# A change to a kernel

A Trainium2 kernel in Tile. Each change is traced through the code before it is run; then its result is given, and at the end why.

## The inputs

From the reference program:

~~~python
D_MODEL = 1024
BATCH = 1
SEQ = 512
DEPTH = 2
N_MIXERS = 4
EPS = 1e-6
D_FF = 2816
REL_BUCKETS = 32
REL_MAX_DIST = 2048
REL_HEADS = 8
A_HEADS = 8
A_HEAD_DIM = D_MODEL // A_HEADS
IDX_HEADS = 8
IDX_DIM = 64
TOPK_MAX = 256
Q_BLOCK = 128
A_SPLITS = (D_MODEL, 2 * D_MODEL, 3 * D_MODEL,
            3 * D_MODEL + IDX_HEADS * IDX_DIM,
            3 * D_MODEL + IDX_HEADS * IDX_DIM + IDX_DIM)
A_IN = 3 * D_MODEL + IDX_HEADS * IDX_DIM + IDX_DIM + IDX_HEADS
B_CHUNK = 128
B_HALF = 3 * D_MODEL
B_GROUPS = 8
C_KERNEL = 31
D_PAIRS = ((128, 1), (512, 4), (2048, 16))
D_NGROUPS = len(D_PAIRS)
D_HEADS = 8
D_HEAD_DIM = 64
D_BLOCK = 128
D_SPAN = D_BLOCK * max(dil for _, dil in D_PAIRS)
D_IN = 3 * D_NGROUPS * D_HEADS * D_HEAD_DIM
D_OUT = D_HEADS * D_HEAD_DIM
kernel_name = "hybrid_interleaved_dsa_gmlp_conv_dilated"
_drawn_inputs = setup_inputs
def setup_inputs(seed: int = 0) -> dict:
    key = jax.random.key(seed)
    ks = jax.random.split(key, 32)
    nrm = lambda k, shape, s: jax.random.normal(k, shape, jnp.float32) * s
    nA, nB, nC, nD = n_uses(0), n_uses(1), n_uses(2), n_uses(3)
    D = D_MODEL
    return {
        "x": nrm(ks[0], (BATCH, SEQ, D), 1.0),
        "norm_g": 1.0 + nrm(ks[1], (DEPTH, 3, D), 0.05),
        "final_g": 1.0 + nrm(ks[2], (D,), 0.05),
        "ffn_w_in": nrm(ks[3], (DEPTH, 2, D, 2 * D_FF), D ** -0.5),
        "ffn_w_out": nrm(ks[4], (DEPTH, 2, D_FF, D), D_FF ** -0.5),
        "rel_table": nrm(ks[5], (REL_BUCKETS, REL_HEADS), 0.5),
        "a_w_in": nrm(ks[6], (nA, D, A_IN), D ** -0.5),
        "a_w_out": nrm(ks[7], (nA, D, D), D ** -0.5),
        "b_w_in": nrm(ks[8], (nB, D, 2 * B_HALF), D ** -0.5),
        "b_b_in": nrm(ks[9], (nB, 2 * B_HALF), 0.02),
        "b_ln_g": 1.0 + nrm(ks[10], (nB, B_HALF), 0.05),
        "b_ln_b": nrm(ks[11], (nB, B_HALF), 0.02),
        "b_w_sp": nrm(ks[12], (nB, B_GROUPS, B_CHUNK, B_CHUNK), B_CHUNK ** -0.5),
        "b_b_sp": 1.0 + nrm(ks[13], (nB, B_GROUPS, B_CHUNK), 0.05),
        "b_w_out": nrm(ks[14], (nB, B_HALF, D), B_HALF ** -0.5),
        "c_w_pw1": nrm(ks[15], (nC, D, 2 * D), D ** -0.5),
        "c_b_pw1": nrm(ks[16], (nC, 2 * D), 0.02),
        "c_w_dw": nrm(ks[17], (nC, C_KERNEL, D), C_KERNEL ** -0.5),
        "c_b_dw": nrm(ks[18], (nC, D), 0.02),
        "c_ln_g": 1.0 + nrm(ks[19], (nC, D), 0.05),
        "c_ln_b": nrm(ks[20], (nC, D), 0.02),
        "c_w_pw2": nrm(ks[21], (nC, D, D), D ** -0.5),
        "c_b_pw2": nrm(ks[22], (nC, D), 0.02),
        "d_w_in": nrm(ks[23], (nD, D, D_IN), D ** -0.5),
        "d_w_out": nrm(ks[24], (nD, D_OUT, D), D_OUT ** -0.5),
    }
def setup_inputs(seed=0):
    import zlib
    import numpy as np
    out = dict(_drawn_inputs(seed))
    spreads = {}
    factors = {'b_b_in': 3.843, 'b_ln_g': 3.371, 'b_ln_b': 8.0, 'b_b_sp': 3.186}
    for name, (base, spread) in spreads.items():
        noise = np.random.default_rng([zlib.crc32(name.encode()), seed]).standard_normal(out[name].shape)
        drawn = base * np.exp(spread * noise) if base else spread * noise
        out[name] = __import__('jax').numpy.asarray(drawn.astype(out[name].dtype))
    for name, factor in factors.items():
        out[name] = (out[name] * factor).astype(out[name].dtype)
    return out
~~~

## The kernel

This version passes the check below. Parts that the changes do not touch are left out, as marked.

~~~python
import itertools
import math
from contextlib import ExitStack
import numpy as np
import concourse.bass as bass
import concourse.tile as tile
from concourse import mybir
from concourse.masks import make_identity
from concourse._compat import with_exitstack
F32 = mybir.dt.float32
F32R = mybir.dt.float32r
I32 = mybir.dt.int32
AF = mybir.ActivationFunctionType
ALU = mybir.AluOpType
PSUM = bass.MemoryType.PSUM
P = 128
D = 1024
S = 512
KD = D // P
NT = S // P
DFF = 2816
EPS = 1e-6
HEADS = 8
IDX_HEADS = 8
IDX_DIM = 64
TOPK = 128
BUCKETS = 32
MAX_DIST = 2048
BH = 3072
NBH = BH // P
GROUPS = 8
GT = NBH // GROUPS
MAGIC = float(0x5F3759DF)
NOT_CAUSAL = -3.0e38
TAKEN = -3.3e38
MASKED = -3.0e38
LOAD = 8
HALF = S // 2
PLAIN = 4
CHUNKS = (2, 4, 3)
FFN_PLAN = "P" * 8 + "SS" + "P" * 8 + "SSSS" + "P" * 8 + "SSS" + "P" * 6
PLAN = FFN_PLAN + "P" * 37 + FFN_PLAN + FFN_PLAN + "P" * 72 + FFN_PLAN + "P" * 6
N_LOADS = sum(4 if k == "S" else 1 for k in PLAN)
N_PIECES = N_LOADS * LOAD
TBW = 640
class WeightStream:
    RINGS = {"raw": 4, "r22": 2, "w": 3, "x": 2}
    FORMS = 7
    def __init__(self, nc, pool, dram):
        self.nc, self.pool, self.dram = nc, pool, dram
        self.spool = None
# ... lines 52 to 66 left out
        self.current, self.at_unit, self.at = -1, -1, LOAD
# ... lines 68 to 71 left out
    def _free(self, ring, below):
        used, n = self.used[ring], self.RINGS[ring]
        return len(used) < n or used[-n] < below
    def _load_to(self, n, between=None):
        while self.loaded < min(n, N_LOADS):
# ... lines 77 to 80 left out
            if ring == "r22":
                t = self.spool.tile([P, LOAD * P], F32, tag="r22", bufs=2, name=f"raw{i}")
            else:
                t = self.pool.tile([P, LOAD * P], F32, tag="raw", bufs=4, name=f"raw{i}")
# ... lines 85 to 94 left out
    def _parts(self, u, ring):
        pool = self.pool if ring == "w" else self.spool
        hi = pool.tile([P, LOAD * P], F32R, tag=ring + "hi", bufs=self.RINGS[ring], name=f"whi{u}")
        lo = pool.tile([P, LOAD * P], F32R, tag=ring + "lo", bufs=self.RINGS[ring], name=f"wlo{u}")
        self.used[ring].append(u)
        self.conv[u] = (hi, lo)
        return hi, lo
    def _split(self, src, hi, lo, s=slice(0, LOAD * P)):
        self.nc.scalar.activation(hi[:, s], src[:, s], AF.Copy)
        self.lo_engine.tensor_tensor(lo[:, s], src[:, s], hi[:, s].bitcast(F32), op=ALU.subtract)
    def start(self, between):
        self._load_to(1, between)
    def first_half(self):
        hi, lo = self._parts(0, "w")
        self._split(self.raw[0], hi, lo, slice(0, LOAD // 2 * P))
        self.converted = 1
    def _prepare(self, u):
# ... lines 112 to 125 left out
        if f in (1, 2):
            t = self.spool.tile([P, LOAD * P], F32, tag="wsum", bufs=2, name=f"wsum{u}")
# ... lines 128 to 158 left out
    def _next(self):
        if self.current < self.at_unit + 1:
            self.current = self.at_unit + 1
        u = self.at_unit = self.current
        if u and self.units[u][0] == "P":
            self._convert_to(u + 1 + min(4, u + 1))
        if self.converted <= u:
            self._convert_to(u + 1)
        assert self.converted > u
        return u
    def ahead(self):
        self.current = self.at_unit + 1
        self._convert_to(self.current + 5)
# ... lines 172 to 184 left out
    def form(self, f, specs):
        assert self.at == LOAD
        u = self._next()
        assert self.units[u][0] == "F" and self.units[u][2] == f
        if f == 0:
            self.specs += specs
        return self.conv[u]
    def background_until(self, done):
        while not done():
            self.background.pop(0)()
@with_exitstack
def tile_trunk(ctx: ExitStack, tc, specs_out, xT, wst, gT, rel, onehot, bu, bv, lng, lnb, wspT, bsp, out):
    nc = tc.nc
    const = ctx.enter_context(tc.tile_pool(name="const", bufs=1))
    wpool = ctx.enter_context(tc.tile_pool(name="wpool", bufs=1))
    small = ctx.enter_context(tc.tile_pool(name="small", bufs=1))
    psum = ctx.enter_context(tc.tile_pool(name="psum", bufs=1, space=PSUM))
    dram = ctx.enter_context(tc.tile_pool(name="dram", bufs=1, space=bass.MemoryType.DRAM))
    ctx.enter_context(tc.manual_schedule())
    counter = [0]
    def uname(s):
        counter[0] += 1
        return f"{s}_{counter[0]}"
    def pad(pool, size):
        pool.tile([P, size // 4], F32, name=uname("pad"))
    W = WeightStream(nc, wpool, wst)
    mm = nc.tensor.matmul
    def bank(tag="acc"):
        return psum.tile([P, 512], F32, tag=tag, bufs=4, name=uname(tag))
    H = [const.tile([P, S], F32, name=f"h{j}") for j in range(KD)]
    pad(const, 480)
    XH = [const.tile([P, S], F32R, name=f"xh{j}") for j in range(KD)]
    XL = [const.tile([P, S], F32R, name=f"xl{j}") for j in range(KD)]
    pad(const, 32)
    pad(small, 32)
    g_sb = const.tile([P, 7, KD], F32, name="g_sb")
    nc.gpsimd.dma_start(g_sb, gT)
    W.start(lambda: nc.sync.dma_start(H[0], xT[0]))
    for j in range(1, KD):
        if j in (2, 4, 6):
            W._load_to(j // 2 + 1)
        nc.sync.dma_start(H[j], xT[j])
    ident = const.tile([P, P], F32, name="ident")
    make_identity(nc, ident)
    ones = const.tile([P, P], F32, name="ones")
    nc.vector.memset(ones, 1.0)
    ones_r = const.tile([P, P], F32R, name="ones_r")
    nc.scalar.activation(ones_r, ones, AF.Copy)
    def rsqrt(v, shape):
        i = small.tile(shape, I32, tag=f"s0_{shape[1]}", bufs=1, name=uname("nwi"))
        t = small.tile(shape, F32, tag=f"s1_{shape[1]}", bufs=1, name=uname("nwt"))
        y = small.tile(shape, F32, tag=f"nwy{shape[1]}", bufs=1, name=uname("nwy"))
        nc.vector.tensor_scalar(i, v.bitcast(I32), 1, None, op0=ALU.logical_shift_right)
        nc.vector.tensor_scalar(y.bitcast(I32), i, -1.0, MAGIC, op0=ALU.mult, op1=ALU.add)
        for _ in range(3):
            nc.vector.tensor_tensor(t, y, y, op=ALU.mult)
            nc.vector.scalar_tensor_tensor(t, t, -0.5, v, op0=ALU.mult, op1=ALU.mult)
            nc.vector.scalar_tensor_tensor(y, t, 1.5, y, op0=ALU.add, op1=ALU.mult)
        return y
    acc = [None]
    def weigh(j, norm):
        g = g_sb[:, norm, j:j + 1]
        nc.scalar.activation(XH[j], H[j], AF.Copy, scale=g)
        nc.vector.scalar_tensor_tensor(XL[j], H[j], g, XH[j].bitcast(F32), op0=ALU.mult, op1=ALU.subtract)
    def square(j, s=slice(0, S), adder=nc.vector):
        if j == 0:
            if s.start == 0:
                acc[0] = small.tile([P, S], F32, tag="acc", bufs=1, name=uname("sqacc"))
            nc.scalar.activation(acc[0][:, s], H[j][:, s], AF.Square)
        else:
            sq = small.tile([P, S], F32, tag="s0_512", bufs=1, name=uname("sq"))
            nc.scalar.activation(sq[:, s], H[j][:, s], AF.Square)
            adder.tensor_tensor(acc[0][:, s], acc[0][:, s], sq[:, s], op=ALU.add)
    def prepare(j, norm):
        weigh(j, norm)
        square(j)
    def token_scale(tag="aux"):
        ah = small.tile([P, S], F32R, tag="s0_512", bufs=1, name=uname("ah"))
        al = small.tile([P, S], F32R, tag="s1_512", bufs=1, name=uname("al"))
        nc.scalar.activation(ah, acc[0], AF.Copy)
        nc.vector.tensor_tensor(al, acc[0], ah.bitcast(F32), op=ALU.subtract)
        ps = bank(tag)
        mm(ps, ones_r, ah, start=True, stop=False)
        mm(ps, ones_r, al, start=False, stop=True)
        v = small.tile([P, S], F32, tag="ms", bufs=1, name=uname("ms"))
        nc.vector.tensor_scalar(v, ps, 1.0 / D, EPS, op0=ALU.mult, op1=ALU.add)
        return rsqrt(v, [P, S])
    def as_columns(rb):
        ps = bank("aux")
        for t in range(NT):
            nc.tensor.transpose(ps[:, t * P:(t + 1) * P], rb[:, t * P:(t + 1) * P], ident)
        c = small.tile([P, NT], F32, tag="rcol", bufs=1, name=uname("rcol"))
        nc.vector.tensor_copy(c, ps.rearrange("p (t q) -> p t q", q=P)[:, :, 0])
        return c
    def mul3(ps, w, x, first, last, **kw):
        (wh, wl), (xh, xl) = w, x
        mm(ps, wh, xh, start=first, stop=False, **kw)
        mm(ps, wh, xl, start=False, stop=False, **kw)
        mm(ps, wl, xh, start=False, stop=last, **kw)
    def x_parts(k):
        return XH[k], XL[k]
    def group(banks, cols, K, spec, parts=x_parts, hooks={}, stop=True):
        for k in range(K):
            for ps, c in zip(banks, cols):
                mul3(ps, W.take(spec(k, c)), parts(k), k == 0, stop and k == K - 1)
            if k in hooks:
                hooks[k]()
        if K in hooks:
            hooks[K]()
    def single(ps, c, K, spec, parts=x_parts):
        for k in range(K):
            mul3(ps, W.take(spec(k, c)), parts(k), k == 0, k == K - 1)
    def split(src, hi, lo):
        nc.scalar.activation(hi, src, AF.Copy)
        nc.vector.tensor_tensor(lo, src, hi.bitcast(F32), op=ALU.subtract)
    def scale_columns(ps):
        for t in range(NT):
            mm(ps[:, t:t + 1], acc[0][:, t * P:(t + 1) * P], ones[:, :1], start=True, stop=True)
        v = small.tile([P, NT], F32, tag="vcol", bufs=1, name=uname("vcol"))
        nc.vector.tensor_scalar(v, ps[:, :NT], 1.0 / D, EPS, op0=ALU.mult, op1=ALU.add)
        return rsqrt(v, [P, NT])
    def scale_rows(rc, ps):
        for t in range(NT):
            mm(ps[:, t * P:(t + 1) * P], rc[:, t:t + 1].broadcast_to([P, P]), ident, start=True, stop=True)
        rb = small.tile([P, S], F32, tag="nwy512", bufs=1, name=uname("rb"))
        rh = small.tile([P, S], F32, tag="ms", bufs=1, name=uname("rh"))
        nc.scalar.activation(rb, ps, AF.Copy)
        nc.scalar.activation(rh, ps, AF.Copy, scale=0.5)
        return rb, rh
    def ffn(layer, which, norm, finish, begin=None, hooks=None, parts=1):
        NJ = DFF // P
        KP = KD // 2
        n1, n2 = slice(0, HALF), slice(HALF, S)
        with tc.tile_pool(name=uname("ffn"), bufs=1) as fp:
            W.spool = fp
            pad(fp, 352 if begin else 448)
            TH = [fp.tile([P, 4, HALF], F32R, name=uname("th")) for _ in range(KP)]
            TL = [fp.tile([P, 4, HALF], F32R, name=uname("tl")) for _ in range(KP)]
            def gate_tile():
                return fp.tile([P, 2, S], F32, tag="gate", bufs=2, name=uname("gate"))
            def y_tiles():
                return (fp.tile([P, 2, S], F32R, tag="yh", bufs=4, name=uname("yh")),
                        fp.tile([P, 2, S], F32R, tag="yl", bufs=4, name=uname("yl")))
            spare = y_tiles()
            pad(fp, 256)
            if begin:
                begin(spare)
            def temp(name):
                return fp.tile([P, S], F32, tag=name, bufs=1, name=uname(name))
            def sums(kp):
                xg, t = [temp("m1"), temp("m5")], [temp("u2"), temp("u3")]
                for i in range(2):
                    k = 2 * kp + i
                    nc.scalar.activation(xg[i], H[k], AF.Copy, scale=g_sb[:, norm, k:k + 1])
                tt = nc.vector.tensor_tensor
                tt(t[0][:, n1], xg[0][:, n2], xg[0][:, n1], op=ALU.subtract)
                tt(t[0][:, n2], xg[1][:, n2], xg[0][:, n2], op=ALU.subtract)
                tt(t[1][:, n1], xg[1][:, n2], t[0][:, n1], op=ALU.subtract)
                tt(t[1][:, n2], xg[1][:, n1], t[1][:, n1], op=ALU.subtract)
                for i in range(2):
                    split(t[i], *(x[kp][:, 2 * i:2 * i + 2].rearrange("p a b -> p (a b)") for x in (TH, TL)))
            def right(f, kp):
                if f in (0, 3, 5):
                    k, s = ((2 * kp, n1), (2 * kp + 1, n1), (2 * kp + 1, n2))[(0, 3, 5).index(f)]
                    return XH[k][:, s], XL[k][:, s]
                i = {1: 0, 4: 1, 2: 2, 6: 3}[f]
                return TH[kp][:, i], TL[kp][:, i]
            def spec_in(k, c):
                return ("ffn_w_in", (layer, which), k * P, [(0, c * P, P)])
            def spec_pairs(pair):
                return [spec_in(2 * kp + odd, col + pair + p)
                        for odd, col in ((0, 0), (0, NJ), (1, NJ), (1, 0)) for p in range(2) for kp in range(KP)]
            R, Y, later = {}, [], []
            def as_y(g):
                yh, yl = y_tiles()
                flat = "p a b -> p (a b)"
                nc.scalar.activation(yh.rearrange(flat), g.rearrange(flat), AF.Copy)
                later.append(lambda: nc.vector.tensor_tensor(yl.rearrange(flat), g.rearrange(flat),
                                                             yh.rearrange(flat).bitcast(F32), op=ALU.subtract))
                Y.append((yh, yl))
            def step():
                for _ in range(min(1, len(later))):
                    later.pop(0)()
            def flush():
                while later:
                    later.pop(0)()
            def plain_pairs(banks, g, begun=0):
                for i in range(begun, 2):
                    nc.vector.tensor_tensor(g[:, i], banks[2 * i], R["b"], op=ALU.mult)
                nc.scalar.activation(g, g, AF.Silu)
                def up():
                    for i in range(2):
                        nc.vector.tensor_tensor(g[:, i], g[:, i], banks[2 * i + 1], op=ALU.mult)
                later.append(up)
                later.append(lambda: as_y(g))
            def two_pairs(pair, tag, between=()):
                A, B, C = bank(tag), bank(tag), bank(tag)
                g = gate_tile()
                specs = spec_pairs(pair)
                copies = {}
                def product(f, ps, first, last, name=None):
                    wh, wl = W.form(f, specs)
                    for p in range(2):
                        for kp in range(KP):
                            s = slice((p * KP + kp) * P, (p * KP + kp + 1) * P)
                            mul3(ps[:, p * HALF:(p + 1) * HALF], (wh[:, s], wl[:, s]), right(f, kp),
                                 first and kp == 0 and p == 0, last and kp == KP - 1, skip_group_check=True)
                    if name:
                        copy(name, ps)
                    W.ahead()
                def copy(name, ps):
                    copies[name] = temp(name)
                    nc.scalar.activation(copies[name], ps, AF.Copy)
                def halves(x):
                    return x.rearrange("p (q n) -> p q n", n=HALF)
                between = list(between)
                def tick():
                    if between:
                        between.pop(0)()
                    step()
                product(0, A, True, True, "m1")
                tick()
                product(1, C, True, True, "m5")
                tick()
                product(2, A, False, True, "u2")
                tick()
                product(3, B, True, True)
                nc.vector.tensor_tensor(g[:, :, n1], halves(B), halves(copies["m1"]), op=ALU.add)
                tick()
                product(4, A, False, True, "u3")
                nc.vector.tensor_tensor(copies["u3"], copies["u3"], copies["m5"], op=ALU.add)
                tick()
                product(5, C, False, True)
                nc.vector.tensor_tensor(g[:, :, n2], halves(C), halves(copies["u2"]), op=ALU.add)
                nc.vector.tensor_tensor(g, g, R["b"].unsqueeze(1).broadcast_to([P, 2, S]), op=ALU.mult)
                tick()
                product(6, A, False, True)
                flush()
                def up():
                    nc.vector.tensor_tensor(g[:, :, n1], g[:, :, n1], halves(A), op=ALU.mult)
                    nc.vector.tensor_tensor(g[:, :, n2], g[:, :, n2], halves(copies["u3"]), op=ALU.mult)
                later.append(lambda: nc.scalar.activation(g, g, AF.Silu))
                later.append(up)
                later.append(lambda: as_y(g))
            def scale():
                R["ps"] = R.get("ps") or bank("aux")
                R["c"] = scale_columns(R["ps"])
            def spread():
                R["b"], R["h"] = scale_rows(R["c"], R["ps"])
            def hook(k):
                if hooks:
                    hooks[k]()
                elif k in (3, 5):
                    (scale if k == 3 else spread)()
                if k > 4 and not hooks:
                    sums(k - 5)
            banks = [bank() for _ in range(4)]
            group(banks, [0, NJ, 1, NJ + 1], KD, spec_in, hooks={k: lambda k=k: hook(k) for k in range(KD)})
            g = [gate_tile() for _ in range(2)]
            rest = [bank("aux") for _ in range(2)]
            if not hooks:
                plain_pairs(banks, g[0])
            else:
                R["ps"] = bank("aux")
            single(rest[0], 2, KD, spec_in)
            sums(0) if hooks else sums(3)
            step()
            single(rest[1], NJ + 2, KD, spec_in)
            if hooks:
                scale()
                sums(1)
            step()
            rest.append(bank("aux"))
            single(rest[2], 3, KD, spec_in)
            if hooks:
                spread()
                nc.vector.tensor_tensor(g[1][:, 0], rest[0], R["b"], op=ALU.mult)
                plain_pairs(banks, g[0])
                sums(2)
            step()
            rest.append(bank("aux"))
            single(rest[3], NJ + 3, KD, spec_in)
            if hooks:
                sums(3)
            flush()
            done, n_dp = 0, 0
            for ci, dps in enumerate(CHUNKS):
                p0 = done
# ... lines 473 to 476 left out
                    done += PLAIN
                for i in range(dps):
                    pair = PLAIN + 2 * n_dp
                    between = ()
                    if n_dp == 0:
                        between = [lambda: plain_pairs(rest, g[1], 1 if hooks else 0)]
                    two_pairs(pair, "aux" if n_dp % 2 else "acc", between)
                    n_dp += 1
                flush()
                n_k = done - p0
                tag0 = "aux" if n_dp % 2 else "acc"
                tag1 = "acc" if n_dp % 2 else "aux"
                def spec_out(k, c, p0=p0):
                    return ("ffn_w_out", (layer, which), (p0 + k) * P, [(0, c * P, P)])
                end = ci == len(CHUNKS) - 1
                if end:
                    W.spool = None
                n = S // (parts if end else 1)
                for at in range(0, S, n):
                    s = slice(at, at + n)
                    def y_parts(k):
                        return Y[k // 2][0][:, k % 2, s], Y[k // 2][1][:, k % 2, s]
                    def add(j, ps):
                        t = gate_tile()[:, 0]
                        nc.vector.tensor_tensor(t[:, s], ps[:, s], R["h"][:, s], op=ALU.mult)
                        nc.vector.tensor_tensor(H[j][:, s], H[j][:, s], t[:, s], op=ALU.add)
                        if end:
                            finish(j, s)
                    first = [bank(tag0) for _ in range(4)]
                    group([ps[:, s] for ps in first], range(4), n_k, spec_out, y_parts)
                    for j in range(4):
                        add(j, first[j])
                    for j in range(4, KD):
                        ps = bank(tag1)
                        single(ps[:, s], j, n_k, spec_out, y_parts)
                        add(j, ps)
    def load_table(oh_sb):
        rel_sb = bp.tile([BUCKETS, HEADS], F32, name="rel_sb")
        nc.gpsimd.dma_start(rel_sb, rel)
        nc.gpsimd.dma_start(oh_sb, onehot)
        return rel_sb, oh_sb
    def bias_rows(rel_sb, oh_sb, oh):
        rows = bp.tile([HEADS, TBW], F32, name="rows")
        rh = bp.tile([BUCKETS, HEADS], F32R, name="rh")
        rl = bp.tile([BUCKETS, HEADS], F32R, name="rl")
        nc.scalar.activation(oh, oh_sb, AF.Copy)
        split(rel_sb, rh, rl)
        for s in (slice(0, TBW // 2), slice(TBW // 2, TBW)):
            ps = bank("aux")
            mm(ps[:HEADS, :TBW // 2], rh, oh[:, s], start=True, stop=False)
            mm(ps[:HEADS, :TBW // 2], rl, oh[:, s], start=False, stop=True)
            nc.vector.tensor_copy(rows[:, s], ps[:HEADS, :TBW // 2])
        d = dram.tile([HEADS, P, TBW], F32, name="dist")
        nc.gpsimd.dma_start(d, rows.unsqueeze(1).broadcast_to([HEADS, P, TBW]))
        return d
    def mixer_a(dist, next_norm):
        QI0 = 3 * D
        KI0 = QI0 + IDX_HEADS * IDX_DIM
        WI0 = KI0 + IDX_DIM
        def spec_a(k, c):
            if c == "kw":
                return ("a_w_in", (0,), k * P, [(0, KI0, IDX_DIM), (IDX_DIM, WI0, IDX_HEADS)])
            return ("a_w_in", (0,), k * P, [(0, c, P)])
        with ExitStack() as stack:
            ap = stack.enter_context(tc.tile_pool(name="mixa", bufs=1))
            V = [ap.tile([P, D], F32, name=f"v{t}") for t in range(NT)]
            score = {b: ap.tile([P, (b + 1) * P], F32, name=f"score{b}") for b in range(1, NT)}
            pad(ap, 288)
            rq = ap.tile([P, NT], F32, name="rq")
            caus = ap.tile([P, P], F32, name="caus")
            nc.gpsimd.memset(caus, 0.0)
            nc.gpsimd.affine_select(out=caus, in_=caus, compare_op=ALU.is_ge, fill=MASKED, base=0,
                                    pattern=[[-1, P]], channel_multiplier=1)
            mask = {0: caus}
            R = {}
            def scale():
                R["b"] = token_scale("acc")
            kw = bank()
            pq = [bank("aux") for _ in range(4)]
            group([kw] + pq, ["kw"] + [QI0 + P * i for i in range(4)], KD, spec_a, hooks={1: scale})
            rb = R["b"]
            QK = {}
            def projections(heads, tag):
                for h in heads:
                    for which in range(2):
                        ps = bank(tag)
                        for k in range(KD):
                            mul3(ps, W.take(spec_a(k, which * D + h * P)), x_parts(k), k == 0, k == KD - 1)
                            yield
                        t = ap.tile([P, S], F32, tag="qk", bufs=12, name=uname("qk"))
                        if which:
                            nc.vector.tensor_tensor(t, ps, rb, op=ALU.mult)
                        else:
                            nc.scalar.activation(t, ps, AF.Copy)
                        QK[h, which] = t
            def max8(b, m):
                m[0] = ap.tile([P, 8], F32, tag="m8", bufs=4, name=uname("m8"))
                nc.vector.max(m[0], score[b])
            def replace8(b, m):
                nc.vector.match_replace(out=score[b], in_to_replace=m[0], in_values=score[b], imm_value=TAKEN)
            def to_mask(b):
                nc.vector.tensor_scalar(score[b], score[b], (TAKEN + NOT_CAUSAL) / 2, MASKED,
                                        op0=ALU.is_gt, op1=ALU.mult)
                mask[b] = score[b]
            def top_k(b):
                m = [None]
                return [lambda: max8(b, m), lambda: replace8(b, m)] * (TOPK // 8) + [lambda: to_mask(b)]
            def interleave(a, b):
                pairs = [f for ab in zip(a, b) for f in ab]
                n = min(len(a), len(b))
                return pairs + a[n:] + b[n:]
            with tc.tile_pool(name="mixai", bufs=1) as ip:
                ki = ip.tile([P, S], F32, name="ki")
                kh = ip.tile([P, S], F32R, name="kh")
                kl = ip.tile([P, S], F32R, name="kl")
                wiT = ip.tile([IDX_DIM + IDX_HEADS, S], F32, name="wiT")
                wi = ip.tile([P, NT, IDX_HEADS], F32, name="wi")
                lo, hi = slice(0, IDX_DIM), slice(IDX_DIM, P)
                wr = slice(IDX_DIM, IDX_DIM + IDX_HEADS)
                nc.vector.tensor_copy(wiT[wr], kw[wr])
                nc.vector.tensor_tensor(ki[lo], kw[lo], rb[lo], op=ALU.mult)
                nc.scalar.activation(ki[hi], ki[lo], AF.Copy)
# ... lines 599 to 601 left out
                for h in range(IDX_HEADS):
                    a, b = (lo, hi) if h % 2 == 0 else (hi, lo)
                    t = ip.tile([P, S], F32R, name=f"qs{h}")
# ... lines 605 to 622 left out
                def score_one(b, h):
# ... lines 624 to 629 left out
                    rl = ip.tile([P, S], F32, tag="rl", bufs=3, name=uname("rl"))
# ... lines 631 to 660 left out
            vp = stack.enter_context(tc.tile_pool(name="mixav", bufs=1))
            pad(vp, 352)
            O = {}
            first = []
            def spec_o(k, c):
                return ("a_w_out", (0,), k * P, [(0, c * P, P)])
            def out_first():
                first.extend(bank() for _ in range(4))
                for k in range(HEADS - 1):
                    while k not in O:
                        yield
                    for j in range(3):
                        mul3(first[j], W.take(spec_o(k, j)), O[k], k == 0, False)
                        yield
            fill = itertools.chain(projections(range(4, HEADS), "acc"), out_first())
            def filler(n):
                for _ in range(n):
                    next(fill, None)
            prob, tb, turned = {}, {}, {}
            def load_bias(h):
                t = vp.tile([P, S], F32, tag="tb", bufs=3, name=uname("tb"))
                nc.gpsimd.dma_start(t, bass.AP(tensor=dist.tensor, offset=dist.offset + h * P * TBW + P - 1,
                                               ap=[[TBW - 1, P], [1, S]]))
                tb[h] = t
            def logits(h, b):
# ... lines 686 to 688 left out
                lg = vp.tile([P, S], F32, tag="lg", bufs=2, name=uname("lg"))
                pr = vp.tile([P, S], F32, tag="pr", bufs=5, name=uname("pr"))
                st = vp.tile([P, 4], F32, tag="st", bufs=5, name=uname("st"))
# ... lines 692 to 699 left out
            def normalize(h, b):
                n = (b + 1) * P
                pr, st = prob[h, b]
                nc.vector.reciprocal(st[:, 3:4], st[:, 2:3])
                nc.vector.tensor_scalar(pr[:, :n], pr[:, :n], st[:, 3:4], None, op0=ALU.mult)
            def turn(h, b):
                n = (b + 1) * P
                pr, _ = prob.pop((h, b))
                ps = bank("aux")
                for j in range(b + 1):
                    nc.tensor.transpose(ps[:, j * P:(j + 1) * P], pr[:, j * P:(j + 1) * P], ident)
                pT = vp.tile([P, S], F32, tag="pT", bufs=2, name=uname("pT"))
                nc.scalar.activation(pT[:, :n], ps[:, :n], AF.Copy)
                turned[h, b] = pT
            po = [None]
            def values(h, b):
                if b == 0:
                    po[0] = first[3] if first else bank()
                pT = turned.pop((h, b))
                for j in range(b + 1):
                    mm(po[0][:, b * P:(b + 1) * P], V[j][:, h * P:(h + 1) * P], pT[:, j * P:(j + 1) * P],
                       start=j == 0, stop=j == b)
                if b == NT - 1:
                    oh = vp.tile([P, S], F32R, name=f"oh{h}")
                    ol = vp.tile([P, S], F32R, name=f"ol{h}")
                    split(po[0], oh, ol)
                    O[h] = (oh, ol)
# ... lines 727 to 732 left out
            for i in range(len(blocks) + lag + 1):
# ... lines 734 to 746 left out
                if i == 4:
                    W.pops = 1
            def finish(j, ps):
                nc.vector.tensor_tensor(H[j], ps, H[j], op=ALU.add)
                prepare(j, next_norm)
# ... lines 752 to 760 left out
            for j in range(4, KD):
                ps = bank("aux")
                single(ps, j, HEADS, spec_o, lambda k: O[k])
                finish(j, ps)
    def mixer_b(next_norm):
        with tc.tile_pool(name="mixb", bufs=1) as bp:
            V = [bp.tile([P, BH], F32, name=f"bv{t}") for t in range(NT)]
            wT = bp.tile([P, GROUPS, P], F32, name="wT")
            wsum = bp.tile([P, GROUPS, P], F32, name="wsum")
            bs = bp.tile([P, GROUPS, P], F32, name="bs")
            bu_sb = bp.tile([P, NBH], F32, name="bu_sb")
            lng_sb = bp.tile([P, NBH], F32, name="lng_sb")
            lnb_sb = bp.tile([P, NBH], F32, name="lnb_sb")
            stats = bp.tile([P, NT, 6, 6], F32, name="stats")
            mv = bp.tile([P, NT, 2], F32, name="mv")
            ve = bp.tile([P, NT], F32, name="ve")
            pad(bp, 32)
            R = {}
            with tc.tile_pool(name="mixbv", bufs=1) as vp:
                bias = vp.tile([P, BH], F32, name="bias")
                nc.gpsimd.dma_start(bias, bass.AP(tensor=bv.tensor, offset=bv.offset, ap=[[0, P], [1, BH]]))
                nc.gpsimd.dma_start(wT, wspT)
                nc.gpsimd.dma_start(bs, bass.AP(tensor=bsp.tensor, offset=bsp.offset,
                                                ap=[[0, P], [1, GROUPS * P]]))
                nc.gpsimd.dma_start(bu_sb, bu)
                nc.gpsimd.dma_start(lng_sb, lng)
                nc.gpsimd.dma_start(lnb_sb, lnb)
                nc.gpsimd.affine_select(out=wT, in_=wT, compare_op=ALU.is_ge, fill=0.0, base=0,
                                        pattern=[[0, GROUPS], [1, P]], channel_multiplier=-1)
                for c in range(6):
                    tag = "aux" if c % 2 else "acc"
                    banks = [bank(tag) for _ in range(NT)]
                    for k in range(KD):
                        wh, wl = W.take(*[("b_w_in", (0,), k * P, [(0, BH + c * 512 + i * P, P)]) for i in range(4)])
                        for t in range(NT):
                            xh, xl = XH[k][:, t * P:(t + 1) * P], XL[k][:, t * P:(t + 1) * P]
                            mm(banks[t], xh, wh, start=k == 0, stop=False)
                            mm(banks[t], xl, wh, start=False, stop=False)
                            mm(banks[t], xh, wl, start=False, stop=k == KD - 1)
                        if c == 0 and k == 1:
                            R["b"] = token_scale()
                        if c == 0 and k == KD - 1:
                            R["c"] = as_columns(R["b"])
                        if c == 1 and k == 3:
                            for g2 in range(2):
                                ps = bank("acc")
                                mm(ps, ones, wT.rearrange("p g t -> p (g t)")[:, g2 * 512:(g2 + 1) * 512],
                                   start=True, stop=True)
                                nc.scalar.activation(wsum.rearrange("p g t -> p (g t)")[:, g2 * 512:(g2 + 1) * 512],
                                                     ps, AF.Copy)
                    for t in range(NT):
                        z = vp.tile([P, 512], F32, tag="z", bufs=2, name=uname("z"))
                        sl = slice(c * 512, (c + 1) * 512)
                        nc.vector.scalar_tensor_tensor(z, banks[t], R["c"][:, t:t + 1], bias[:, sl],
                                                       op0=ALU.mult, op1=ALU.add)
                        nc.scalar.activation(V[t][:, sl], z, AF.Gelu_apprx_tanh)
                        nc.vector.bn_stats(stats[:, t, c, :], V[t][:, sl])
            rb = R["b"]
            for t in range(NT):
                nc.vector.bn_aggr(mv[:, t, :], stats[:, t].rearrange("p c s -> p (c s)"))
            nc.vector.tensor_scalar(ve, mv[:, :, 1], EPS, None, op0=ALU.add)
            rs = rsqrt(ve, [P, NT])
            normed = [0]
            def normalize(c, t):
                v = V[t][:, c * 512:(c + 1) * 512]
                nc.vector.tensor_scalar(v, v, mv[:, t, 0:1], rs[:, t:t + 1], op0=ALU.subtract, op1=ALU.mult)
                normed[0] += 1
            W.background += [lambda c=c, t=t: normalize(c, t) for c in range(6) for t in range(NT)]
            CH = 8
            with tc.tile_pool(name="mixbu", bufs=1) as up:
                Y = {}
                def u_part(d):
                    ps = bank("acc")
                    single(ps, d, KD, lambda k, c: ("b_w_in", (0,), k * P, [(0, c * P, P)]))
                    u = up.tile([P, S], F32, tag="u", bufs=3, name=uname("u"))
                    nc.vector.tensor_tensor(u, ps, rb, op=ALU.mult)
                    nc.scalar.activation(u, u, AF.Gelu_apprx_tanh, bias=bu_sb[:, d:d + 1])
                    return u
                def gated(d, u):
# ... lines 840 to 844 left out
                    t1 = up.tile([P, P], F32, tag="t1", bufs=2, name=uname("t1"))
                    nc.vector.scalar_tensor_tensor(t1, wsum[:, g, :], lnb_sb[:, d:d + 1], bs[:, g, :],
                                                   op0=ALU.mult, op1=ALU.add)
                    y = up.tile([P, NT, P], F32, tag="y", bufs=1, name=uname("y"))
                    nc.vector.scalar_tensor_tensor(y, ps.rearrange("p (t q) -> p t q", q=P), lng_sb[:, d:d + 1],
                                                   t1.unsqueeze(1).broadcast_to([P, NT, P]),
                                                   op0=ALU.mult, op1=ALU.add)
                    yf = y.rearrange("p t q -> p (t q)")
                    nc.vector.tensor_tensor(yf, yf, u, op=ALU.mult)
                    yh = up.tile([P, S], F32R, tag="byh", bufs=CH + 1, name=uname("byh"))
                    yl = up.tile([P, S], F32R, tag="byl", bufs=CH + 1, name=uname("byl"))
                    split(yf, yh, yl)
                    Y[d] = (yh, yl)
                def out_part(ch):
                    d0 = ch * CH
                    last = d0 + CH == NBH
                    def spec(k, c):
                        return ("b_w_out", (0,), (d0 + k) * P, [(0, c * P, P)])
                    banks = {j: bank("acc") for j in range(4)} if last else {}
                    if last:
                        group(banks.values(), range(4), CH, spec, lambda k: Y[d0 + k])
                    for j in range(KD):
                        if j not in banks:
                            banks[j] = bank("aux" if last else "acc")
                            single(banks[j], j, CH, spec, lambda k: Y[d0 + k])
                        nc.vector.tensor_tensor(H[j], banks[j], H[j], op=ALU.add)
                        if last:
                            prepare(j, next_norm)
                u, lag = {}, 2
                for d in range(NBH + lag):
                    if d < NBH:
                        u[d] = u_part(d)
                    if d >= lag:
                        gated(d - lag, u.pop(d - lag))
                    if d > lag and (d - lag) % CH == 0:
                        out_part((d - lag) // CH - 1)
                out_part(NBH // CH - 1)
    def into(norm):
        return lambda j, s: prepare(j, norm)
    def behind(k):
        if k + 1 < KD:
            weigh(k + 1, 0)
        square(k)
        if k == 3:
            dist.append(bias_rows(*table))
    W.first_half()
    weigh(0, 0)
    with tc.tile_pool(name="bias", bufs=1) as bp:
        table, dist = [], []
        def begin(spare):
            oh, oh_sb = (t.rearrange("p a b -> p (a b)")[:BUCKETS, :TBW] for t in spare)
            table.extend(load_table(oh_sb.bitcast(F32)))
            table.append(oh)
        ffn(0, 0, 0, into(1), begin, {k: lambda k=k: behind(k) for k in range(KD)})
    mixer_a(dist[0], 2)
    ffn(0, 1, 2, into(3))
    ffn(1, 0, 3, into(4))
    mixer_b(5)
    parts = 2
    nt = NT // parts
    sq = []
    def finish(j, s):
        if j < KD - 1:
            square(j, s)
        else:
            if not sq:
                sq.append(small.tile([P, S], F32, tag="s1_512", bufs=1, name="last_sq"))
            nc.scalar.activation(sq[0][:, s], H[j][:, s], AF.Square)
        nc.scalar.activation(H[j][:, s], H[j][:, s], AF.Copy, scale=g_sb[:, 6, j:j + 1])
        if s.start and j in (4, 5):
            (norm_scale if j == 4 else norm_rest)(slice(0, s.start), False)
    R = {}
    def norm_scale(s, end):
        sums = [bank("aux") for _ in range(nt)]
        for part in (acc[0], sq[0]):
            for t in range(nt):
                at = s.start + t * P
                mm(sums[t][:, :1], part[:, at:at + P], ones[:, :1], start=part is not sq[0], stop=part is sq[0])
        v = small.tile([P, nt], F32, tag="v", bufs=1, name=uname("v"))
        for t in range(nt):
            nc.vector.tensor_scalar(v[:, t:t + 1], sums[t][:, :1], 1.0 / D, EPS, op0=ALU.mult, op1=ALU.add)
        R["c"] = rsqrt(v, [P, nt])
    def norm_rest(s, end):
        rc = R["c"]
        ps = bank("aux")
        for t in range(nt):
            at = s.start + t * P
            mm(ps[:, at:at + P], rc[:, t:t + 1].broadcast_to([P, P]), ident, start=True, stop=True)
        rb = small.tile([P, S], F32, tag="nwy512", bufs=1, name=uname("last_rb"))
        nc.scalar.activation(rb[:, s], ps[:, s], AF.Copy)
        for j in range(KD):
            o = H[j][:, s]
            if end and j not in (0, 3, 6):
                nc.vector.tensor_tensor(o, o, ps[:, s], op=ALU.mult)
            else:
                nc.gpsimd.tensor_tensor(o, o, rb[:, s], op=ALU.mult)
            queue = nc.gpsimd if not end else nc.sync if j % 2 else nc.scalar
            queue.dma_start(out[j, :, s], o)
    ffn(1, 1, 5, finish, parts=parts)
    tail = slice(S - S // parts, S)
    norm_scale(tail, True)
    norm_rest(tail, True)
    assert len(W.specs) == N_PIECES
    specs_out += W.specs
def _buckets():
    m = np.arange(TBW)
    d = np.maximum(S - 1 - m, 0)
    half = BUCKETS // 2
    df = np.maximum(d, 1).astype(np.float32)
    large = half + (np.log(df / np.float32(half)) / np.float32(math.log(MAX_DIST / half))
                    * np.float32(BUCKETS - half)).astype(np.int32)
    b = np.where(d < half, d, np.minimum(large, BUCKETS - 1))
    return (np.arange(BUCKETS)[:, None] == b[None, :]).astype(np.float32)
def kernel(**inputs):
    import concourse.bacc as bacc
# ... lines 960 to 975 left out
    }
    nc = bacc.Bacc("TRN2", target_bir_lowering=False, num_devices=1, dynamic_dma_scratch_size=8192)
    aps = [nc.dram_tensor(f"in_{n}", v.shape, mybir.dt.from_np(v.dtype), kind="ExternalInput").ap()
           for n, v in arrays.items()]
    out = nc.dram_tensor("out_0", (KD, P, S), F32, kind="ExternalOutput").ap()
# ... lines 981 to 992 left out
~~~

## The check

Each version is built for the chip and then run in the instruction-level simulator with its race detector on. The run must end, and the outputs must be finite and agree with the reference within bounds. A version can fail by a data race, a semaphore race, a deadlock, NaN or inf, wrong values, a read of memory that it has not written, or a refusal by the build. The simulator fills memory that was never written with NaN and refuses most reads of bytes that still belong to an earlier tile. Tile gives a tile its slot at its first write; tiles of one tag take their slots in the order in which the code first writes them, while other ready work may be reordered; a deadlock over slots is found when the kernel is built. The race detector takes semaphore waits and drains, with what follows from them, as order. Queue order serves between TensorE's matmuls and transposes, except in the row-tile case below; on another engine it does not order a compute instruction's write after an earlier compute instruction's read, whatever the distance. It also counts as data races, when nothing orders them, two engines on one PSUM bank and 32-partition quadrant, reads included; two matmuls from different row tiles of one tiling mode into one bank and quadrant; and two Pool instructions in which different Q7 cores both read or both write the same 16 partitions, the cores being counted from each operand's start partition. A wait on an engine's compute instruction covers its earlier compute instructions. Most reads of SBUF or PSUM bytes last written under another tensor's name are refused, padding included.

## Change 1, to the kernel above

~~~diff
--- before.py
+++ after.py
@@ -255,9 +255,23 @@
             sq = small.tile([P, S], F32, tag="s0_512", bufs=1, name=uname("sq"))
             nc.scalar.activation(sq[:, s], H[j][:, s], AF.Square)
             adder.tensor_tensor(acc[0][:, s], acc[0][:, s], sq[:, s], op=ALU.add)
+    behind_it = []
     def prepare(j, norm):
-        weigh(j, norm)
-        square(j)
+        g = g_sb[:, norm, j:j + 1]
+        nc.scalar.activation(XH[j], H[j], AF.Copy, scale=g)
+        if j == 0:
+            acc[0] = small.tile([P, S], F32, tag="acc", bufs=1, name=uname("sqacc"))
+            nc.scalar.activation(acc[0], H[j], AF.Square)
+        else:
+            sq = small.tile([P, S], F32, tag=f"s{j % 2}_512", bufs=1, name=uname("sq"))
+            nc.scalar.activation(sq, H[j], AF.Square)
+        def rest():
+            nc.vector.scalar_tensor_tensor(XL[j], H[j], g, XH[j].bitcast(F32), op0=ALU.mult, op1=ALU.subtract)
+            if j:
+                nc.vector.tensor_tensor(acc[0], acc[0], sq, op=ALU.add)
+        behind_it.append(rest)
+        while len(behind_it) > (j < KD - 1):
+            behind_it.pop(0)()
     def token_scale(tag="aux"):
         ah = small.tile([P, S], F32R, tag="s0_512", bufs=1, name=uname("ah"))
         al = small.tile([P, S], F32R, tag="s1_512", bufs=1, name=uname("al"))
@@ -311,7 +325,7 @@
         nc.scalar.activation(rb, ps, AF.Copy)
         nc.scalar.activation(rh, ps, AF.Copy, scale=0.5)
         return rb, rh
-    def ffn(layer, which, norm, finish, begin=None, hooks=None, parts=1):
+    def ffn(layer, which, norm, finish, begin=None, hooks=None, parts=1, aside=None, mids={}):
         NJ = DFF // P
         KP = KD // 2
         n1, n2 = slice(0, HALF), slice(HALF, S)
@@ -434,8 +448,8 @@
             def hook(k):
                 if hooks:
                     hooks[k]()
-                elif k in (3, 5):
-                    (scale if k == 3 else spread)()
+                elif k in (5, 7):
+                    (scale if k == 5 else spread)()
                 if k > 4 and not hooks:
                     sums(k - 5)
             banks = [bank() for _ in range(4)]
@@ -480,6 +494,8 @@
                     between = ()
                     if n_dp == 0:
                         between = [lambda: plain_pairs(rest, g[1], 1 if hooks else 0)]
+                    if aside:
+                        aside(n_dp)
                     two_pairs(pair, "aux" if n_dp % 2 else "acc", between)
                     n_dp += 1
                 flush()
@@ -503,7 +519,8 @@
                         if end:
                             finish(j, s)
                     first = [bank(tag0) for _ in range(4)]
-                    group([ps[:, s] for ps in first], range(4), n_k, spec_out, y_parts)
+                    group([ps[:, s] for ps in first], range(4), n_k, spec_out, y_parts,
+                          hooks=mids if at else {})
                     for j in range(4):
                         add(j, first[j])
                     for j in range(4, KD):
@@ -526,9 +543,9 @@
             mm(ps[:HEADS, :TBW // 2], rh, oh[:, s], start=True, stop=False)
             mm(ps[:HEADS, :TBW // 2], rl, oh[:, s], start=False, stop=True)
             nc.vector.tensor_copy(rows[:, s], ps[:HEADS, :TBW // 2])
-        d = dram.tile([HEADS, P, TBW], F32, name="dist")
-        nc.gpsimd.dma_start(d, rows.unsqueeze(1).broadcast_to([HEADS, P, TBW]))
-        return d
+        return rows, dram.tile([HEADS, P, TBW], F32, name="dist")
+    def spread_bias(rows, d, h):
+        nc.gpsimd.dma_start(d[h:h + 1], rows[h:h + 1].unsqueeze(1).broadcast_to([1, P, TBW]))
     def mixer_a(dist, next_norm):
         QI0 = 3 * D
         KI0 = QI0 + IDX_HEADS * IDX_DIM
@@ -553,7 +570,7 @@
                 R["b"] = token_scale("acc")
             kw = bank()
             pq = [bank("aux") for _ in range(4)]
-            group([kw] + pq, ["kw"] + [QI0 + P * i for i in range(4)], KD, spec_a, hooks={1: scale})
+            group([kw] + pq, ["kw"] + [QI0 + P * i for i in range(4)], KD, spec_a, hooks={4: scale})
             rb = R["b"]
             QK = {}
             def projections(heads, tag):
@@ -797,7 +814,7 @@
                             mm(banks[t], xh, wh, start=k == 0, stop=False)
                             mm(banks[t], xl, wh, start=False, stop=False)
                             mm(banks[t], xh, wl, start=False, stop=k == KD - 1)
-                        if c == 0 and k == 1:
+                        if c == 0 and k == 4:
                             R["b"] = token_scale()
                         if c == 0 and k == KD - 1:
                             R["c"] = as_columns(R["b"])
@@ -886,7 +903,7 @@
             weigh(k + 1, 0)
         square(k)
         if k == 3:
-            dist.append(bias_rows(*table))
+            dist.extend(bias_rows(*table))
     W.first_half()
     weigh(0, 0)
     with tc.tile_pool(name="bias", bufs=1) as bp:
@@ -895,8 +912,9 @@
             oh, oh_sb = (t.rearrange("p a b -> p (a b)")[:BUCKETS, :TBW] for t in spare)
             table.extend(load_table(oh_sb.bitcast(F32)))
             table.append(oh)
-        ffn(0, 0, 0, into(1), begin, {k: lambda k=k: behind(k) for k in range(KD)})
-    mixer_a(dist[0], 2)
+        ffn(0, 0, 0, into(1), begin, {k: lambda k=k: behind(k) for k in range(KD)},
+            aside=lambda i: 0 < i <= HEADS and spread_bias(*dist, i - 1))
+    mixer_a(dist[1], 2)
     ffn(0, 1, 2, into(3))
     ffn(1, 0, 3, into(4))
     mixer_b(5)
@@ -911,8 +929,6 @@
                 sq.append(small.tile([P, S], F32, tag="s1_512", bufs=1, name="last_sq"))
             nc.scalar.activation(sq[0][:, s], H[j][:, s], AF.Square)
         nc.scalar.activation(H[j][:, s], H[j][:, s], AF.Copy, scale=g_sb[:, 6, j:j + 1])
-        if s.start and j in (4, 5):
-            (norm_scale if j == 4 else norm_rest)(slice(0, s.start), False)
     R = {}
     def norm_scale(s, end):
         sums = [bank("aux") for _ in range(nt)]
@@ -940,7 +956,8 @@
                 nc.gpsimd.tensor_tensor(o, o, rb[:, s], op=ALU.mult)
             queue = nc.gpsimd if not end else nc.sync if j % 2 else nc.scalar
             queue.dma_start(out[j, :, s], o)
-    ffn(1, 1, 5, finish, parts=parts)
+    head = slice(0, S // parts)
+    ffn(1, 1, 5, finish, parts=parts, mids={2: lambda: norm_scale(head, False), 5: lambda: norm_rest(head, False)})
     tail = slice(S - S // parts, S)
     norm_scale(tail, True)
     norm_rest(tail, True)
~~~

### Trace

1. The hunks in order.
 - `prepare`: the two ACT instructions stay at call time. The DVE pair (XL[j], the add into acc[0]) moves into `rest`, queued in `behind_it`. sq now alternates between tags s0_512 and s1_512.
 - `ffn`: new arguments `aside` and `mids`.
 - `hook`: scale moves from k=3 to k=5, spread from 5 to 7 (one aux bank).
 - The double-pair loop calls `aside(n_dp)`.
 - The output group gets `hooks=mids if at else {}`.
 - `bias_rows` returns rows and the DRAM tile; `spread_bias` writes one head per DMA.
 - `mixer_a` scale goes to k=4 and `mixer_b` token_scale to k=4.
 - `dist.extend`, `aside=` and `dist[1]` replace the old single item.
 - `finish` loses its calls to norm_scale and norm_rest, which become `mids` {2, 5} of the last ffn.

2. `prepare`, trips by hand. At j=0 the list length is 1, and `1 > True` is false, so nothing runs. At j=1 the length is 2 and rest(0) runs; `if j` skips its add, so the unbound sq is never touched. At j=2 rest(1) runs. At j=3 sq takes s1_512 again; its holder sq1 was last read by rest(1), issued at j=2, so the release needs nothing later than the new write. At j=7 `j < KD - 1` is False and both remaining entries run. The list is empty before the next phase's first read of XL or acc[0]. `g`, `j` and `sq` are locals of each call, so late binding does no harm.

3. Could s1_512 be held by something else during prepare? Its other users are `al`, the [P, 512] rsqrt's `t`, and `last_sq`. The first two are read for the last time inside token_scale and rsqrt, whose y sits in nwy512. `last_sq` is made only in the last ffn, whose finish uses `square` and s0_512. The tag is free. acc[0] at j=0 is written by ACT under tag acc after the earlier scale readers; Tile adds that wait.

4. `hook` in the three ffns without hooks. k=5: `scale` takes R["ps"] from aux and writes four columns, then sums(0). k=7: `spread` fills R["b"] and R["h"], then sums(2). `plain_pairs(banks, g[0])` comes after the group, so R["b"] exists. rest then takes four aux banks; the fourth takes R["ps"]'s slot, whose last readers are the two activations of `scale_rows` at k=7, before it. Nothing waits backward. scale's acc[0] is complete by step 2.

5. `mixer_a` at k=4: kw holds one acc bank and pq four aux banks; `token_scale("acc")` takes a second acc bank, so two of four. `mixer_b`, c=0: `banks` are four acc banks and token_scale uses aux. as_columns still follows at k=7. Both fit; rb's first reads come after the groups.

6. `spread_bias`: `aside(n_dp)` is called for n_dp 0 to 8 (2+4+3 trips); `0 < i <= HEADS` passes i=1 to 8, so h=0 to 7, every head once. `dist` is filled at k=3 of the first group, long before. Source `rows[h:h+1]` is one partition, [1, 1, 640] broadcast to [1, 128, 640]; a source may repeat elements. Destination d[h:h+1] matches. `rows` lives in pool bp, open around the whole ffn. load_bias reads from h*81920+127 to h*81920+127+127*639+511 = h*81920+81791, inside head h's 81920 elements, all of them written. `dist[1]` is the tile d, the same object as before. Closed.

7. Now `mids`. In the last ffn, `parts=2`, so `n` is 256 in the last chunk and `at` takes 0 and 256. At `at`=256 the group gets {2: norm_scale(head), 5: norm_rest(head)}. The last chunk has 3 double pairs, so n_k=6 (22 = 4 + 18 pairs in all, the last six here), and both keys are reached. Is the head's data complete? The `at`=0 pass calls finish for j=0 to 7 on columns 0 to 255, so acc[0] and sq[0] hold that half. The data side is sound.

8. Which banks are live at that point? The printed lines are `tag0 = "aux" if n_dp % 2 else "acc"` and `first = [bank(tag0) for _ in range(4)]`. n_dp starts at 0 and rises once per double pair: 2, 6, 9 after the three chunks. `pair = PLAIN + 2 * n_dp` with 22 pairs agrees with 9. Lines 473 to 476 are left out, but the printed indexing leaves no room for another count. 9 % 2 = 1, so in the last chunk tag0 is "aux" and tag1 is "acc".

9. `bank` uses `bufs=4` per tag. With acc and aux that is 8 banks, all that the Trainium skill gives a partition of PSUM. At `at`=256, k=0 writes first[0] to first[3], so all four aux slots are taken. They stay live through k=5 and until `add(j, first[j])` after the group.

10. At k=2 the hook runs norm_scale: `sums = [bank("aux") for _ in range(nt)]`, nt=2. The first write is `mm(sums[0][:, :1], ...)`, the fifth live aux tile. Could a slot become free? The slot it needs is freed when first[0] has had all its accesses. Those are the matmuls of k=3, 4 and 5 and the DVE read in `add(0, first[0])`.

11. Could those go ahead of the norm_scale matmul? `tc.manual_schedule()` is entered, and the k=3 matmuls are traced after it on the same engine, TensorE. The Trainium skill says its MATMULs start and complete in program order. So sums[0] waits for first[0]'s release, which waits for matmuls queued behind sums[0]'s own. That is a cycle on every schedule. Even reordering k=3 to 5 ahead would contradict the written order.

12. What did the removed block have here? `if s.start and j in (4, 5)` ran inside finish after `add(0..3)`, when the four aux banks of `first` had been read, while singles used acc. Slots were then free. The moved call loses that property. norm_rest at k=5 asks for another aux bank with first still live.

13. Nothing found before this point fails. The remaining suspicions (queued DVE work, split DMAs, later scales) closed in steps 2 to 6. The slot cycle is certain, since it follows from counts and not from timing. Forecast: the build or run stops on a deadlock over the aux PSUM slots in the last ffn.

Verdict before the run: it deadlocks (chance of passing: 4 in 100).

### Result

The version deadlocked.

~~~text
DeadlockException: Deadlock detected!
Tile aux_1441_18507 (needed by I-18509, InstMatmult from kernel.py::938) is waiting for a slot of tag 'aux' of pool 'psum' (bufs=4); all of that tag's slots are held by aux_1437_18459, aux_1438_18460, aux_1439_18461, aux_1440_18462.
Tile whi485_18542 (needed by I-18544, InstActivation from kernel.py::148) is waiting for a slot of tag 'whi' of pool 'wpool' (bufs=3); all of that tag's slots are held by whi482_18415, whi483_18463, whi484_18491.
If the tiles on a line above must be live at the same time, raise bufs= for their tag or give some of them another tag.
  line 999, in kernel: with tile.TileContext(nc) as tc:
~~~

## Trying a fix

Steps 8 to 11 found it. aux_1441_18507, written at line 938, is `sums[0]` of the head `norm_scale`; holders aux_1437_18459 to aux_1440_18462 are `first`. whi485_18542 is the weight stream stalled behind it. `norm_rest` also takes an `aux` bank with `first` still live. Head banks need `acc`, idle during this group.

~~~diff
--- before.py
+++ after.py
@@ -932,5 +932,5 @@
     R = {}
     def norm_scale(s, end):
-        sums = [bank("aux") for _ in range(nt)]
+        sums = [bank("aux" if end else "acc") for _ in range(nt)]
         for part in (acc[0], sq[0]):
             for t in range(nt):
@@ -943,5 +943,5 @@
     def norm_rest(s, end):
         rc = R["c"]
-        ps = bank("aux")
+        ps = bank("aux" if end else "acc")
         for t in range(nt):
             at = s.start + t * P
~~~

The four `acc` banks at k=2 belong to the first half's singles, whose reads in `add` are already issued. The head takes two and then one, so no slot waits on later matmuls; the second half's singles reuse them after reads issued at k=2 and k=5. The tail keeps `aux`, by then drained. PSUM stays at eight banks. The remaining risk is a race in the moved DVE work or split DMAs, which the deadlock would have hidden; the trace found none. Chance of passing: 88 in 100.

The patched version passed the check.

The pass confirms that the head's banks were the fault, and both waits of the message are gone; the patched version was not run on a chip. The patch cures the fault and adds no order beyond `acc` slot reuse, behind reads written earlier. It keeps both `mids` calls and gives up no part of the change. The tail still takes `aux`. The two patched lines were tested only together.

## Why change 1 failed

A tile's first write may wait for accesses on any engine, but where its own engine's written order is fixed, as `tc.manual_schedule()` does here, none of them may be, or depend on, an instruction written after that write on that engine. With TensorE's order fixed and all of the tag's slots held by tiles whose remaining matmuls are written after the waiting matmul, none of them frees its slot. The rule comes from the message and from the code: `tc.manual_schedule()` is entered, and the message shows that the later matmuls of `first` did not go ahead of the waiting one. In the earlier kernel the calls stood in `finish` at j 4 and 5, after `add(0..3)` had read the aux banks.

On a chip. The build stops while the instructions are being ordered, so no program exists and nothing reaches a chip.

The trace in hindsight. Steps 8 to 11 decided it: the parity gives "aux", four slots are live, and the fifth request comes at k=2. Step 2 holds in the recount, both on the release of sq1's slot and on the list being empty before the next phase. The patched version keeps the queued `rest`, the later scales and the split bias DMAs, so the closures of steps 2 to 6 stand under the check. The weight-slot wait in the second message line was not foreseen.

To carry over. When a call that allocates PSUM tiles moves into a hook inside an accumulation group, count the group's live banks of that tag at the hook, working out which tag the parity selects, and check whether any holder can be released before the hook's first write.
